# Second PSUM bank for the k and conv-x projections of the second block's layers, with later transposes regrouped

A Trainium2 kernel in raw Bass, reviewed for correctness before it was run.

## The reference

~~~python
import math
import jax, jax.numpy as jnp
from jax import lax
import numpy as np
D_MODEL = 1024
BATCH = 1
SEQ = 512
DEPTH = 1
CHUNK = 64
N_META = 16
N_HEADS = 8
HEAD_DIM = 64
V_HEAD_DIM = 2 * HEAD_DIM
ATT_QK = N_HEADS * 2 * HEAD_DIM
ATT_V = N_HEADS * V_HEAD_DIM
CONV_CH = D_MODEL
CONV_K = 31
D_FF = 2816
FFN_CONV_K = 3
QB = 128
NEG_INF = -1e30
IN_COLS = 2 * ATT_QK + ATT_V + 2 * CONV_CH + 2 * D_MODEL
def _rms(x, w, eps=1e-6):
    xf = x.astype(jnp.float32)
    y = xf * lax.rsqrt(jnp.mean(xf * xf, axis=-1, keepdims=True) + eps)
    return (y * w.astype(jnp.float32)).astype(x.dtype)
def _layernorm(x, w, b, eps=1e-5):
    xf = x.astype(jnp.float32)
    mu = jnp.mean(xf, axis=-1, keepdims=True)
    xc = xf - mu
    y = xc * lax.rsqrt(jnp.mean(xc * xc, axis=-1, keepdims=True) + eps)
    return (y * w.astype(jnp.float32) + b.astype(jnp.float32)).astype(x.dtype)
def _causal_dwconv(x, w, b):
    k, c = w.shape
    y = lax.conv_general_dilated(
        x, w[:, None, :].astype(x.dtype), window_strides=(1,), padding=[(k - 1, 0)],
        dimension_numbers=('NWC', 'WIO', 'NWC'), feature_group_count=c)
    return y + b.astype(x.dtype)
def _diff_attention(q, k, v, lam, cid):
    b, lp = q.shape[0], q.shape[1]
    nblk = lp // QB
    qf = q.astype(jnp.float32) * (HEAD_DIM ** -0.5)
    kf = k.astype(jnp.float32)
    vf = v.astype(jnp.float32)
    def block(i):
        start = i * QB
        qb = lax.dynamic_slice_in_dim(qf, start, QB, axis=1)
        qc = lax.dynamic_slice_in_dim(cid, start, QB, axis=0)
        s = jnp.einsum('bqhmd,bkhmd->bhmqk', qb, kf)
        mask = cid[None, :] <= qc[:, None]
        p = jax.nn.softmax(jnp.where(mask, s, NEG_INF), axis=-1)
        a = p[:, :, 0] - lam * p[:, :, 1]
        return jnp.einsum('bhqk,bkhe->bqhe', a, vf)
    o = lax.map(block, jnp.arange(nblk))
    return jnp.moveaxis(o, 0, 1).reshape(b, lp, N_HEADS, V_HEAD_DIM)
def first_inputs(seed: int = 0) -> dict:
    key = jax.random.key(seed)
    ks = jax.random.split(key, 24)
    f32 = jnp.float32
    nrm = lambda k, shape, scale: (jax.random.normal(k, shape, f32) * scale)
    gain = lambda k, shape: 1.0 + 0.05 * jax.random.normal(k, shape, f32)
    L = DEPTH
    return {
        "x": nrm(ks[0], (BATCH, SEQ, D_MODEL), 1.0),
        "meta_tokens": nrm(ks[1], (N_META, D_MODEL), 0.5),
        "norm_mix_w": gain(ks[2], (L, D_MODEL)),
        "w_in": nrm(ks[3], (L, D_MODEL, IN_COLS), D_MODEL ** -0.5),
        "lambda_q1": nrm(ks[4], (L, HEAD_DIM), 0.1),
        "lambda_k1": nrm(ks[5], (L, HEAD_DIM), 0.1),
        "lambda_q2": nrm(ks[6], (L, HEAD_DIM), 0.1),
        "lambda_k2": nrm(ks[7], (L, HEAD_DIM), 0.1),
        "subln_w": gain(ks[8], (L, V_HEAD_DIM)),
        "conv_dw_w": nrm(ks[9], (L, CONV_K, CONV_CH), CONV_K ** -0.5),
        "conv_dw_b": nrm(ks[10], (L, CONV_CH), 0.02),
        "conv_ln_w": gain(ks[11], (L, CONV_CH)),
        "conv_ln_b": nrm(ks[12], (L, CONV_CH), 0.02),
        "w_conv_out": nrm(ks[13], (L, CONV_CH, D_MODEL), CONV_CH ** -0.5),
        "w_out": nrm(ks[14], (L, D_MODEL, D_MODEL), D_MODEL ** -0.5),
        "norm_ffn_w": gain(ks[15], (L, D_MODEL)),
        "w_up": nrm(ks[16], (L, D_MODEL, 2 * D_FF), D_MODEL ** -0.5),
        "ffn_dw_w": nrm(ks[17], (L, FFN_CONV_K, 2 * D_FF), FFN_CONV_K ** -0.5),
        "ffn_dw_b": nrm(ks[18], (L, 2 * D_FF), 0.02),
        "w_down": nrm(ks[19], (L, D_FF, D_MODEL), D_FF ** -0.5),
        "norm_final_w": gain(ks[20], (D_MODEL,)),
    }
def first_block(x, meta_tokens, norm_mix_w, w_in, lambda_q1, lambda_k1, lambda_q2, lambda_k2,
              subln_w, conv_dw_w, conv_dw_b, conv_ln_w, conv_ln_b, w_conv_out, w_out,
              norm_ffn_w, w_up, ffn_dw_w, ffn_dw_b, w_down, norm_final_w):
    b, s, d = x.shape
    total = s + N_META
    lp = ((total + QB - 1) // QB) * QB
    meta = jnp.broadcast_to(meta_tokens[None].astype(x.dtype), (b, N_META, d))
    h = jnp.concatenate([meta, x], axis=1)
    h = jnp.pad(h, ((0, 0), (0, lp - total), (0, 0)))
    pos = jnp.arange(lp)
    cid = jnp.where(pos < N_META, 0, (pos - N_META) // CHUNK + 1)
    splits = [ATT_QK, 2 * ATT_QK, 2 * ATT_QK + ATT_V,
              2 * ATT_QK + ATT_V + 2 * CONV_CH, 2 * ATT_QK + ATT_V + 2 * CONV_CH + D_MODEL]
    for l in range(DEPTH):
        lambda_init = 0.8 - 0.6 * math.exp(-0.3 * l)
        n = _rms(h, norm_mix_w[l])
        z = n @ w_in[l]
        q, k, v, glu, g_att, g_conv = jnp.split(z, splits, axis=-1)
        lam = (jnp.exp(jnp.sum(lambda_q1[l].astype(jnp.float32) * lambda_k1[l].astype(jnp.float32)))
               - jnp.exp(jnp.sum(lambda_q2[l].astype(jnp.float32) * lambda_k2[l].astype(jnp.float32)))
               + lambda_init)
        q = q.reshape(b, lp, N_HEADS, 2, HEAD_DIM)
        k = k.reshape(b, lp, N_HEADS, 2, HEAD_DIM)
        v = v.reshape(b, lp, N_HEADS, V_HEAD_DIM)
        o = _diff_attention(q, k, v, lam, cid)
        y_att = (_rms(o, subln_w[l]) * (1.0 - lambda_init)).reshape(b, lp, ATT_V).astype(h.dtype)
        u = glu[..., :CONV_CH] * jax.nn.sigmoid(glu[..., CONV_CH:])
        u = _causal_dwconv(u, conv_dw_w[l], conv_dw_b[l])
        u = jax.nn.silu(_layernorm(u, conv_ln_w[l], conv_ln_b[l]))
        y_conv = u @ w_conv_out[l]
        m = jax.nn.sigmoid(g_att) * y_att + jax.nn.sigmoid(g_conv) * y_conv
        h = h + m @ w_out[l]
        n2 = _rms(h, norm_ffn_w[l])
        up = _causal_dwconv(n2 @ w_up[l], ffn_dw_w[l], ffn_dw_b[l])
        gate, val = jnp.split(up, 2, axis=-1)
        h = h + (jax.nn.silu(gate) * val) @ w_down[l]
    out = _rms(h, norm_final_w)
    return out[:, N_META:N_META + s]
DEPTH_2 = 2
EXPAND = 2
D_MIX = EXPAND * D_MODEL
D_CONV = D_MIX // 2
D_RET = D_MIX - D_CONV
CONV_GROUPS = 8
CONV_K_2 = 3
RET_HEADS = 8
RET_HEAD_DIM = D_RET // RET_HEADS
CHUNK_2 = 128
ROPE_BASE = 10000.0
NORM_EPS = 1e-6
IN_COLS_2 = 4 * D_CONV + 4 * D_RET
def rms_norm(x, g, eps=NORM_EPS):
    xf = x.astype(jnp.float32)
    y = xf * lax.rsqrt(jnp.mean(xf * xf, axis=-1, keepdims=True) + eps)
    return (y * g.astype(jnp.float32)).astype(x.dtype)
def rotary_tables(positions):
    half = RET_HEAD_DIM // 2
    inv_freq = 1.0 / (ROPE_BASE ** (jnp.arange(half, dtype=jnp.float32) / half))
    ang = positions.astype(jnp.float32)[..., None] * inv_freq
    return jnp.cos(ang)[:, :, None, :], jnp.sin(ang)[:, :, None, :]
def apply_rotary(x, cos, sin):
    xf = x.astype(jnp.float32)
    x1, x2 = jnp.split(xf, 2, axis=-1)
    return jnp.concatenate([x1 * cos - x2 * sin, x2 * cos + x1 * sin], axis=-1).astype(x.dtype)
def causal_depthwise_conv(u, w):
    c = u.shape[-1]
    return lax.conv_general_dilated(
        u, w.astype(u.dtype)[:, None, :], window_strides=(1,), padding=[(CONV_K_2 - 1, 0)],
        dimension_numbers=("NWC", "WIO", "NWC"), feature_group_count=c)
def retention_chunkwise(q, k, v, log_gamma):
    b, s, h, dh = q.shape
    n = s // CHUNK_2
    q = q.reshape(b, n, CHUNK_2, h, dh)
    k = k.reshape(b, n, CHUNK_2, h, dh) * (dh ** -0.5)
    v = v.reshape(b, n, CHUNK_2, h, dh)
    idx = jnp.arange(CHUNK_2, dtype=jnp.float32)
    diff = idx[:, None] - idx[None, :]
    causal = diff >= 0
    decay = jnp.where(causal[None], jnp.exp(log_gamma[:, None, None] * jnp.where(causal, diff, 0.0)[None]), 0.0)
    scores = jnp.einsum("bnihd,bnjhd->bnhij", q, k).astype(jnp.float32) * decay
    intra = jnp.einsum("bnhij,bnjhe->bnihe", scores, v.astype(jnp.float32))
    k_w = jnp.exp((CHUNK_2 - 1 - idx)[:, None] * log_gamma[None, :])
    kv = jnp.einsum("bnjhd,bnjhe->nbhde", k.astype(jnp.float32) * k_w[:, :, None],
                    v.astype(jnp.float32))
    chunk_decay = jnp.exp(CHUNK_2 * log_gamma)[None, :, None, None]
    def step(state, kv_n):
        return chunk_decay * state + kv_n, state
    init = jnp.zeros((b, h, dh, dh), jnp.float32)
    _, prev = lax.scan(step, init, kv)
    q_w = jnp.exp((idx + 1.0)[:, None] * log_gamma[None, :])
    cross = jnp.einsum("bnihd,nbhde->bnihe", q.astype(jnp.float32) * q_w[:, :, None], prev)
    return (intra + cross).reshape(b, s, h, dh)
def second_inputs(seed: int = 0) -> dict:
    key = jax.random.key(seed)
    kx, kp, kn1, kw1, kc, kw2, kn2 = jax.random.split(key, 7)
    x = jax.random.normal(kx, (BATCH, SEQ, D_MODEL), jnp.float32)
    offsets = jax.random.randint(kp, (BATCH, 1), 0, 1024, dtype=jnp.int32)
    positions = offsets + jnp.arange(SEQ, dtype=jnp.int32)[None, :]
    pre_norm = 1.0 + 0.05 * jax.random.normal(kn1, (DEPTH_2, D_MODEL), jnp.float32)
    w_in = jax.random.normal(kw1, (DEPTH_2, D_MODEL, IN_COLS_2), jnp.float32) * D_MODEL ** -0.5
    conv_w = jax.random.normal(kc, (DEPTH_2, CONV_K_2, D_CONV), jnp.float32) * CONV_K_2 ** -0.5
    w_out = jax.random.normal(kw2, (DEPTH_2, D_MIX, D_MODEL), jnp.float32) * D_MIX ** -0.5
    post_norm = 1.0 + 0.05 * jax.random.normal(kn2, (DEPTH_2, D_MODEL), jnp.float32)
    return {"x": x, "positions": positions, "pre_norm": pre_norm, "w_in": w_in,
            "conv_w": conv_w, "w_out": w_out, "post_norm": post_norm}
def second_block(x, positions, pre_norm, w_in, conv_w, w_out, post_norm):
    b, s, _ = x.shape
    cos, sin = rotary_tables(positions)
    log_gamma = jnp.log1p(-jnp.exp2(-5.0 - jnp.arange(RET_HEADS, dtype=jnp.float32)))
    cuts = [D_CONV, 2 * D_CONV, 3 * D_CONV, 4 * D_CONV,
            4 * D_CONV + D_RET, 4 * D_CONV + 2 * D_RET, 4 * D_CONV + 3 * D_RET]
    for layer in range(DEPTH_2):
        h = rms_norm(x, pre_norm[layer])
        proj = jnp.einsum("bsd,dp->bsp", h, w_in[layer])
        c_b, c_c, c_x, c_z, r_q, r_k, r_v, r_z = jnp.split(proj, cuts, axis=-1)
        y_conv = c_b * causal_depthwise_conv(c_c * c_x, conv_w[layer])
        y_conv = y_conv * jax.nn.silu(c_z)
        q = apply_rotary(r_q.reshape(b, s, RET_HEADS, RET_HEAD_DIM), cos, sin)
        k = apply_rotary(r_k.reshape(b, s, RET_HEADS, RET_HEAD_DIM), cos, sin)
        v = r_v.reshape(b, s, RET_HEADS, RET_HEAD_DIM)
        ret = retention_chunkwise(q, k, v, log_gamma)
        ret = ret * lax.rsqrt(jnp.mean(ret * ret, axis=-1, keepdims=True) + NORM_EPS)
        y_ret = ret.reshape(b, s, D_RET).astype(h.dtype) * jax.nn.silu(r_z)
        mix = jnp.concatenate([y_conv.astype(h.dtype), y_ret], axis=-1)
        out = jnp.einsum("bse,ed->bsd", mix, w_out[layer])
        x = x + rms_norm(out, post_norm[layer]).astype(x.dtype)
    return x
def setup_inputs(seed=0):
    out = dict(first_inputs(seed))
    for name, value in second_inputs(seed + 1).items():
        if name != "x":
            out[name + "_2"] = value
    return out
def reference(
    x, meta_tokens, norm_mix_w, w_in, lambda_q1, lambda_k1, lambda_q2, lambda_k2, subln_w,
    conv_dw_w, conv_dw_b, conv_ln_w, conv_ln_b, w_conv_out, w_out, norm_ffn_w, w_up, ffn_dw_w,
    ffn_dw_b, w_down, norm_final_w, positions_2, pre_norm_2, w_in_2, conv_w_2, w_out_2,
    post_norm_2,
):
    x = first_block(
        x, meta_tokens, norm_mix_w, w_in, lambda_q1, lambda_k1, lambda_q2, lambda_k2, subln_w,
        conv_dw_w, conv_dw_b, conv_ln_w, conv_ln_b, w_conv_out, w_out, norm_ffn_w, w_up,
        ffn_dw_w, ffn_dw_b, w_down, norm_final_w,
    )
    return second_block(
        x, positions_2, pre_norm_2, w_in_2, conv_w_2, w_out_2, post_norm_2,
    )
_drawn_inputs = setup_inputs
def setup_inputs(seed=0):
    import zlib
    import numpy as np
    out = dict(_drawn_inputs(seed))
    spreads = {}
    factors = {'conv_ln_b': 3.718}
    for name, (base, spread) in spreads.items():
        noise = np.random.default_rng([zlib.crc32(name.encode()), seed]).standard_normal(out[name].shape)
        drawn = base * np.exp(spread * noise) if base else spread * noise
        out[name] = __import__('jax').numpy.asarray(drawn.astype(out[name].dtype))
    for name, factor in factors.items():
        out[name] = (out[name] * factor).astype(out[name].dtype)
    return out
~~~

## The kernel before

This version passed the check below.

Parts that the change does not touch are left out, as marked.

~~~python
import concourse.bass as bass
from concourse import mybir
from contextlib import ExitStack
P = 128
D = 1024
KT = D // P
SEQ = 512
META = 16
T1 = META + SEQ
ROW = 576
LOW = 256
HIGH = T1 - LOW
CW = 256
NQT = SEQ // P
HD = 64
CHUNK = 64
TAPS = 31
PAD = TAPS - 1
DFF = 2816
FT = DFF // P
FTAPS = 3
FPAD = FTAPS - 1
LAYERS = 2
RH = 8
LAMBDA_INIT = 0.2
NEG = -1e30
TWO_PI = 6.283185307179586
# ... lines 28 to 30 left out
ROUND = 12582912.0
PI_MAX = 3.1415925
B_GLU, B_ATT, B_CO, B_WO, B_FF, B_LAY = 0, 4, 14, 16, 18, 35
LAY_B = 20
LAY_F = 36
FF_B = 6
C_DW, C_FW = 0, 256
C_FB = C_FW + 132
C_SUB = C_FB + 44
C_V = 512
V_CB, V_LW, V_LB, V_MIX, V_FFN, V_PRE, V_ADD = [C_V + 8 * n for n in range(6)] + [C_V + 56]
C_C2 = C_V + 80
ST_MIX, ST_HEADS, ST_LN, ST_FFN, ST_LAY = 0, 1, 5, 6, 7
LAY_ST = 6
LAY_BC = 2
ST_END = ST_LAY + LAYERS * LAY_ST
BC_END = ST_LAY + LAYERS * LAY_BC
KINDS = [None, 0, 1, 2, 3]
UNITS = 10
SM_STEPS = 2 * (2 + 3 * 3 + 7)
G_TAPS = 10
A_TAPS = TAPS - G_TAPS
def build(nc, io, out):
    fp32, f32r, i32 = mybir.dt.float32, mybir.dt.float32r, mybir.dt.int32
    ALU, ACT, AX = mybir.AluOpType, mybir.ActivationFunctionType, mybir.AxisListType
# ... lines 56 to 64 left out
    with ctx:
        def sb(name, shape, dt=fp32, at=None):
            return (at or ctx).enter_context(nc.sbuf_tensor(name, shape, dt))
        def sem(name):
            return ctx.enter_context(nc.semaphore(name))
# ... lines 70 to 146 left out
        acc = [ctx.enter_context(nc.psum_tensor(f"acc{j}", [P, 2, 512], fp32)) for j in range(2)]
        sc = ctx.enter_context(nc.psum_tensor("sc", [P, 2, 512], fp32))
        tr = ctx.enter_context(nc.psum_tensor("tr", [P, 2, 512], fp32))
# ... lines 150 to 237 left out
        def _(pool):
# ... lines 239 to 271 left out
            power(ST_FFN, 5)
            pool.memset(z[:, :, 0:FPAD], 0.0).then_inc(s["pads_done"], 1)
            for half in range(2):
                for jj in range(2):
                    pool.wait_ge(evac[jj], 2 * B_LAY - 1 + 2 * half)
                pool.memset(h[:, half * 4:half * 4 + 4, META:], 0.0).then_inc(s["h_zero"], 1)
            with pool.Fori(0, LAYERS) as l:
                power(l * LAY_ST + ST_LAY, 4)
                power(l * LAY_ST + ST_LAY + 1, 4)
                pool.wait_ge(s["st_pow"], l * LAY_ST + ST_LAY + 2)
                for hh in range(2):
                    pool.tensor_tensor(pp2[:, 4 * hh:4 * hh + 4], pw[:, 0:4], pw[:, 0:4], ALU.mult).then_inc(s["pp"], 1)
                    pool.tensor_copy(pp[:, 4 * hh:4 * hh + 4], pw[:, 0:4]).then_inc(s["pp"], 1)
                with pool.Fori(0, 4) as i:
                    pool.wait_ge(s["st_var"], l * LAY_ST + i + ST_LAY + 3)
                    pool.tensor_tensor(pw[:, 0:8], var[:, 0:8], minus_half[:, 0:8], ALU.pow).then_inc(s["pwh"], 1)
                    pool.wait_ge(s["pwh"], l * 4 + i + 1)
                    pool.wait_ge(s["pp"], l * 4 + 4)
                    pool.tensor_tensor(pw[:, 0:8], pw[:, 0:8], pp[:, :], ALU.mult).then_inc(s["st_pow"], 1)
            power(ST_END, 4)
        @block.tensor
        def _(pe):
            def tile(j, jj, f, b, x_hi_, x_lo_, width, kt=KT, k0=0, start=True, stop=True,
                     ready=None, part=None):
                ks = range(kt) if part is None else part
                if ks[0] == 0:
                    if jj == 0:
                        pe.wait_ge(lo_full[j], b + 1)
                    if start:
                        pe.wait_ge(evac[jj], f + 1)
                pieces = [(0, 0, width, 0)] if width <= 512 else [(0, 0, LOW, 512 - LOW), (1, LOW, HIGH, 0)]
                for k in ks:
                    if ready is not None:
                        pe.wait_ge(s[ready[0]], ready[1] + k + 1)
                    passes = ((w_hi, x_lo_), (w_hi, x_hi_), (w_lo, x_hi_))
                    for p, (w, x) in enumerate(passes):
                        for bank, c, n, at_ in pieces:
                            last = pe.matmul(acc[jj][:, bank, at_:at_ + n], w[j][:, k, jj * P:(jj + 1) * P],
                                             x[:, k0 + k, c:c + n],
                                             start=start and k == 0 and p == 0,
                                             stop=stop and k == kt - 1 and p == 2)
                return last
            def steps_in_turn(kt):
                return [(jj, [k]) for k in range(5) for jj in range(2)] + [(0, range(5, kt)), (1, range(5, kt))]
            def steps_last_late(kt):
                return [(jj, ks) for ks in (range(kt - 2), range(kt - 2, kt)) for jj in range(2)]
            def chunk(j, b, f, x_hi_, x_lo_, width, kt=KT, ready=None, steps=None):
                for jj, ks in steps(kt) if steps else ((0, range(kt)), (1, range(kt))):
                    last = tile(j, jj, f, b, x_hi_, x_lo_, width, kt, ready=None if jj else ready, part=ks)
                    if ks[-1] == kt - 1:
                        last.then_inc(acc_full[jj], 1)
            def token_sums(r, srcs, last_col):
                blocks = [q * P for q in range(NQT)] + ([last_col] if last_col else [])
# ... lines 325 to 376 left out
            with pe.Fori(0, 4) as i:
                b1 = i * 2 + B_ATT + 1
                f1 = i * 4 + 2 * B_ATT + 2
                def v_block(q):
# ... lines 381 to 391 left out
                    if q >= NQT - 1:
                        last.then_inc(acc_full[jj], 1)
                done = [0]
                def fill(n):
                    for x in range(done[0], done[0] + n):
                        c, jj, k = x // (2 * KT), x // KT % 2, x % KT
                        last = tile((1, 0, 1)[c], jj, f1 + 1 + c, b1 + (c + 1) // 2, n_hi, n_lo, T1, part=[k])
                        if k == KT - 1:
                            last.then_inc(acc_full[jj], 1)
                    done[0] += n
                unit0 = i * UNITS
                def scores(uu):
# ... lines 404 to 426 left out
                    last.then_inc(s["s_full"], 1)
                def turn(uu):
                    kind = KINDS[uu % 5]
                    a = e[:, uu % 2, 0]
# ... lines 431 to 486 left out
            def g_conv(a, b):
                for x in range(a, b):
                    j, jj, k = x // (2 * KT), x // KT % 2, x % KT
                    last = tile(j, jj, 2 * B_CO - 2 + j, B_CO - 1, n_hi, n_lo, T1, part=[k])
                    if k == KT - 1:
                        last.then_inc(acc_full[jj], 1)
            pe.wait_ge(s["rb_full"], ST_HEADS + 4)
            pe.wait_ge(s["mean_all"], KT + 1)
# ... lines 495 to 522 left out
            def feed_forward(b0, f0, g0, n, kt):
# ... lines 524 to 527 left out
                with pe.Fori(0, 2) as i:
                    for j in range(2):
                        chunk(j, i + (b0 + n), i * 2 + (f0 + 2 * n) + j, m_hi, m_lo, SEQ, kt,
                              ready=("gl_full", g0) if j == 0 else None, steps=None if j else steps_last_late)
            with pe.Fori(0, 2) as g:
                feed_forward(g * FF_B + B_FF, g * (2 * FF_B) + 2 * B_FF, g * KT, 4, KT)
            pe.wait_ge(s["pos_f"], 1)
            pe.matmul(sc[:, 0, 0:SEQ], ones[0:1, 0:1].to_broadcast([1, P]), sin[0:1, :], start=True,
                      stop=True).then_inc(s["pos_full"], 1)
            feed_forward(B_FF + 2 * FF_B, 2 * (B_FF + 2 * FF_B), 2 * KT, 3, FT - 2 * KT)
            pe.wait_ge(s["pos_done"], 1)
            with pe.Fori(0, LAYERS) as l:
                b_l = l * LAY_B + B_LAY
                f_l = l * LAY_F + 2 * B_LAY
                st_l = l * LAY_ST + ST_LAY
                bc_l = l * LAY_BC + ST_LAY
                pe.wait_ge(s["ss_full"], l * (2 * KT) + 3 * KT)
                token_sums(None, [ssum], 0)
                broadcast(st_l, [tr], 0)
                tile(0, 0, f_l, b_l, s_hi, s_lo, SEQ, ready=("n_full", l * KT + 2 * KT)).then_inc(acc_full[0], 1)
                tile(0, 1, f_l, b_l, s_hi, s_lo, SEQ, part=range(0, 6))
                pe.wait_ge(s["ss_full"], l * (2 * KT) + 4 * KT)
                token_sums(None, [ssum], 0)
                tile(0, 1, f_l, b_l, s_hi, s_lo, SEQ, part=range(6, KT)).then_inc(acc_full[1], 1)
                tile(1, 0, f_l + 1, b_l, s_hi, s_lo, SEQ).then_inc(acc_full[0], 1)
                broadcast(st_l + 1, [tr], 0)
                tile(1, 1, f_l + 1, b_l, s_hi, s_lo, SEQ).then_inc(acc_full[1], 1)
                with pe.Fori(0, 4) as i:
                    b1, f1 = b_l + i * 2, f_l + i * 4
                    hd0 = l * 8 + i * 2
                    pe.wait_ge(lo_full[0], b1 + 2)
                    for q in range(NQT):
                        jj = q // 2
                        if q % 2 == 0:
                            pe.wait_ge(evac[jj], f1 + 3)
                        for k in range(KT):
                            for p, (x, w) in enumerate(((s_lo, w_hi), (s_hi, w_hi), (s_hi, w_lo))):
                                last = pe.matmul(acc[jj][:, 0, (q % 2) * CW:(q % 2 + 1) * CW],
                                                 x[:, k, q * P:(q + 1) * P], w[0][:, k, :],
                                                 start=k == 0 and p == 0, stop=k == KT - 1 and p == 2)
                        if q % 2:
                            last.then_inc(acc_full[jj], 1)
                    def z_steps(a, b):
                        for x in range(a, b):
                            last = tile(1, x // KT, f1 + 3, b1 + 1, s_hi, s_lo, SEQ, part=[x % KT])
                            if x % KT == KT - 1:
                                last.then_inc(acc_full[x // KT], 1)
                    def scores_t(hh):
                        if hh == 0:
                            pe.wait_ge(s["qk_full"], l * 16 + i * 4 + 4)
                            pe.wait_ge(s["rb_full"], bc_l + 2)
                        else:
                            pe.wait_ge(s["st_full"], hd0 + 1)
                        for kb in range(NQT):
                            w = SEQ - kb * P
                            dst = scores_at(kb)
                            last = pe.matmul(dst, rk[:, hh, kb * P:(kb + 1) * P], rq[:, hh, kb * P:SEQ],
                                             start=True, stop=True)
                        last.then_inc(s["st_psum"], 1)
                    def retain(hh):
# ... lines 588 to 592 left out
                        for q in range(NQT):
                            for kb in range(q + 1):
                                c = st_at(kb) + (q - kb) * P
                                last = pe.matmul(dst[:, q * P:(q + 1) * P], st[:, c:c + P],
                                                 rv[:, kb, hh * P:(hh + 1) * P], start=kb == 0, stop=kb == q)
                        last.then_inc(s["ro_psum"], 1)
                    def turn(hh):
                        pe.wait_ge(s["retm"], hd0 + hh + 1)
                        for q in range(NQT):
                            last = pe.transpose(sc[:, hh, q * P:(q + 1) * P], rq[:, hh, q * P:(q + 1) * P], ident[:, :])
                        last.then_inc(s["turned"], 1)
                    scores_t(0)
                    z_steps(0, 4)
                    scores_t(1)
                    retain(0)
                    z_steps(4, 8)
                    retain(1)
                    z_steps(8, 16)
                    for jj in range(2):
                        tile(0, jj, f1 + 4, b1 + 2, s_hi, s_lo, SEQ).then_inc(acc_full[jj], 1)
                        turn(jj)
                    chunk(1, b1 + 2, f1 + 5, s_hi, s_lo, SEQ)
                with pe.Fori(0, 3) as i:
                    b1, f1 = b_l + i * 2 + 9, f_l + i * 4 + 18
                    for n in range(4):
                        chunk(n % 2, b1 + n // 2, f1 + n, s_hi, s_lo, SEQ)
                for n in range(2):
                    chunk(n, b_l + 15, f_l + 30 + n, s_hi, s_lo, SEQ)
                with pe.Fori(0, 4) as i:
                    b1, f1 = b_l + i + 16, f_l + i + 32
                    for jj, ks in steps_last_late(KT):
                        last = tile(0, jj, f1, b1, x_hi, x_lo, SEQ, stop=False,
                                    ready=("c_done", l * 8) if jj == 0 else None, part=ks)
                    last.then_inc(s["wo_half"], 1)
                    for jj in range(2):
                        tile(1, jj, f1, b1, x_hi, x_lo, SEQ, k0=8, start=False,
                             ready=("ret_done", l * 8) if jj == 0 else None).then_inc(acc_full[jj], 1)
            pe.wait_ge(s["ss_full"], (2 * LAYERS + 3) * KT)
            token_sums(None, [ssum], 0)
            pe.wait_ge(s["obw"], KT)
            pe.wait_ge(s["st_var"], ST_END + 1)
            for q in range(NQT):
                if q >= 2:
                    pe.wait_ge(s["o_cp"], q - 1)
                for dst, src, c in ((tr if q % 2 else acc[0], ob, 0), (sc if q % 2 else acc[1], h, META)):
                    for t in range(KT):
                        last = pe.transpose(dst[:, t // 4, (t % 4) * P:(t % 4 + 1) * P],
                                            src[:, t, c + q * P:c + (q + 1) * P], ident[:, :])
                last.then_inc(s["o_tr"], 1)
# ... lines 642 to 646 left out
        def _(act):
            def hi(j, b, wait):
                act.wait_ge(raw_full[j], b * 16 + 16)
                if wait is not None:
                    act.wait_ge(wait[0], wait[1])
                act.activation(w_hi[j][:, :, :], raw[j][:, :, :], ACT.Copy).then_inc(hi_full[j], 1)
            def hi_for(j, b, f):
                hi(j, b, (acc_full[1], f - 1))
            def copy_tile(jj, f, dst, func=ACT.Copy, scale=1.0, src=None):
                act.wait_ge(acc_full[jj], f + 1)
                act.activation(dst, pair(acc[jj]) if src is None else src, func, scale=scale).then_inc(evac[jj], 1)
            def square(n, t, src, wait, j=None, width=T1, first=False):
                act.wait_ge(wait[0], wait[1])
                if not first:
                    act.wait_ge(s["ss_full"], n + t - 1)
                act.activation(sq[:, t % 2 if j is None else j, 0:width], src, ACT.Square).then_inc(s["sq_full"], 1)
            def rstd(r, srcs, meta):
                act.wait_ge(s["st_bc"], r + 1)
# ... lines 665 to 668 left out
                last.then_inc(s["rb_full"], 1)
            def round_n(idx, width):
                for t in range(KT):
                    act.wait_ge(s["nf_full"], idx + (t + 1))
                    act.activation(n_hi[:, t, 0:width], nf[:, t % 2, 0:width], ACT.Copy).then_inc(s["nh_full"], 1)
            for n, name in enumerate(("lambda_q1", "lambda_k1", "lambda_q2", "lambda_k2")):
                act.dma_start(lam4[:, n * HD:(n + 1) * HD], io[name]).then_inc(s["ld_small"], 16)
            for q in range(NQT + 1):
                c, n = (META + q * P, P) if q < NQT else (0, META)
# ... lines 678 to 797 left out
            with act.Fori(0, 2) as i:
                for j in range(2):
                    f = i * 2 + 2 * B_CO + j
                    hi_for(1 - j, i + B_CO + j, f + 1)
                    for jj in range(2):
                        t = i * 4 + 2 * j + jj
                        act.wait_ge(s["m_full"], t + 1)
                        act.activation(one(m_hi[:, ds(t, 1), 0:T1]), nf[:, jj, :], ACT.Copy).then_inc(s["mh_full"], 1)
            def squares_of_h(i, b, f, n, nxt=True, src=h, width=T1):
                for j in range(2):
                    if j == 0 or nxt:
                        hi_for(1 - j, b + j, f + j + 1)
                    for jj in range(2):
                        t = i * 4 + 2 * j + jj
                        act.wait_ge(evac[jj], f + j + 2)
                        act.wait_ge(s["ss_full"], t + (n - 1))
                        act.activation(sq[:, jj, 0:width], one(src[:, ds(t, 1), :]), ACT.Square).then_inc(s["sq_full"], 1)
            with act.Fori(0, 2) as i:
                squares_of_h(i, i + B_WO, i * 2 + 2 * B_WO, KT)
            rstd(ST_FFN, [tr], 1)
            act.dma_start(cos[0:1, :].bitcast(i32), io["positions_2"]).then_inc(s["ld_pos"], 16)
            round_n(KT, T1)
            def up(b0, f0, g0, n):
                with act.Fori(0, n) as i:
# ... lines 822 to 836 left out
                    for jj in range(2):
                        act.wait_ge(s["g_full"], tl + jj + 1)
                        act.activation(one(m_hi[:, ds(i * 2 + jj, 1), 0:SEQ]), nf[:, jj, 0:SEQ], ACT.Copy).then_inc(s["gh_full"], 1)
            with act.Fori(0, 2) as g:
                b_g = g * FF_B + B_FF
# ... lines 842 to 849 left out
            act.wait_ge(s["trig_s"], 1)
            act.activation(cos[:, :], cos[:, :], ACT.Sin).then_inc(s["trig_done"], 1)
            act.activation(sin[:, :], sin[:, :], ACT.Sin, scale=freq[:, 1:2]).then_inc(s["trig_done"], 1)
            with act.Fori(0, LAYERS) as l:
                b_l = l * LAY_B + B_LAY
# ... lines 855 to 867 left out
                with act.Fori(0, 4) as i:
# ... lines 869 to 885 left out
                    for jj in range(2):
                        act.wait_ge(evac[jj], f1 + 5)
                        act.activation(rk[:, jj, :], rk[:, jj, :], ACT.Silu).then_inc(s["z_silu"], 1)
                    hi_for(1, b1 + 2, f1 + 5)
                    for hh in range(2):
# ... lines 891 to 911 left out
                def project(i, nxt=True):
# ... lines 913 to 915 left out
                    for jj in range(2):
                        act.wait_ge(acc_full[jj], f1 + 1)
                        act.wait_ge(s["ss_full"], l * (2 * KT) + i * 2 + (4 * KT + jj - 1))
                        act.activation(one(ob[:, ds(i * 2 + jj, 1), :]), acc[jj][:, 0, :], ACT.Copy)
                        act.activation(sq[:, jj, 0:SEQ], acc[jj][:, 0, :], ACT.Square).then_inc(evac[jj], 1)
                    if nxt:
                        hi(1, b1 + 1, (acc_full[1], f1 + 1))
# ... lines 923 to 933 left out
        def _(dve):
# ... lines 935 to 938 left out
            def start_sum(n):
                dve.memset(ssum[:, :], 0.0).then_inc(s["ss_zero"], 1)
            def add_square(n, t, wait, j, width=T1):
                dve.wait_ge(wait[0], wait[1])
                dve.wait_ge(s["ss_zero"], ss_now[0])
# ... lines 944 to 948 left out
            def mean_square(r, cols, scale, eps):
                dve.wait_ge(s["st_sum"], r + 1)
                dve.tensor_scalar(var[:, 0:cols], sc[:, 0, 0:cols], scale, eps, ALU.mult,
                                  ALU.add).then_inc(s["st_var"], 1)
            def normalise(r, idx, weight, c0, width):
                dve.wait_ge(s["rb_full"], r + 1)
                def rest(t):
                    dve.wait_ge(s["nh_full"], idx + (t + 1))
                    dve.tensor_tensor(n_lo[:, t, 0:width], nf[:, t % 2, 0:width],
                                      n_hi[:, t, 0:width].bitcast(fp32), ALU.subtract).then_inc(s["n_full"], 1)
                for t in range(KT):
                    if t >= 2:
# ... lines 961 to 994 left out
            normalise(ST_MIX, 0, lambda t: column(V_MIX + t), 0, T1)
            def tap(t, k, before, first=False):
                src = one(u[:, ds(t, 1), k:k + T1])
                dst = one(y[:, ds(t, 1), :])
                w = par[:, ds(t + (C_DW + 8 * k), 1)]
                if before is not None:
                    dve.wait_ge(s["conv"], before)
                if first:
                    dve.tensor_scalar(dst, src, w, par[:, ds(t + V_CB, 1)], ALU.mult, ALU.add).then_inc(s["conv"], 1)
                else:
                    dve.scalar_tensor_tensor(out=dst, in0=src, scalar=w, in1=dst, op0=ALU.mult,
# ... lines 1006 to 1022 left out
            def glu(i, taps):
# ... lines 1024 to 1032 left out
                for jj in range(2):
                    dve.wait_ge(acc_full[jj], f + 2)
                    dve.tensor_tensor(one(u[:, ds(i * 2 + jj, 1), PAD:]), pair(acc[jj]), sq[:, jj, :],
                                      ALU.mult).then_inc(evac[jj], 1)
# ... lines 1037 to 1138 left out
            for t in range(KT):
                if t >= 2:
                    dve.wait_ge(s["su_full"], t - 1)
                dve.tensor_tensor(nf[:, t % 2, :], y[:, t, :], rb[:, 0, :], ALU.mult).then_inc(s["t_full"], 1)
                if t:
                    rest_u(t - 1)
# ... lines 1145 to 1147 left out
            with dve.Fori(0, 2) as i:
                for j in range(2):
                    f = i * 2 + 2 * B_CO + j
                    lo(1 - j, i + B_CO + j)
                    for jj in range(2):
                        t = i * 4 + 2 * j + jj
                        dve.wait_ge(acc_full[jj], f + 1)
                        dve.scalar_tensor_tensor(out=nf[:, jj, :], in0=one(ga[:, ds(t, 1), :]), scalar=1.0,
                                                 in1=pair(acc[jj]), op0=ALU.add, op1=ALU.mult).then_inc(evac[jj], 1)
                        dve.wait_ge(evac[jj], f + 2)
                        dve.scalar_tensor_tensor(out=nf[:, jj, :], in0=nf[:, jj, :], scalar=0.5,
# ... lines 1159 to 1164 left out
            def add_to_h(i, b, f, n=None, nxt=True, c0=0):
                for j in range(2):
                    if j == 0 or nxt:
                        lo(1 - j, b + j)
                    for jj in range(2):
                        h_t = one(h[:, ds(i * 4 + 2 * j + jj, 1), c0:])
                        dve.wait_ge(acc_full[jj], f + j + 1)
                        dve.tensor_tensor(h_t, acc[jj][:, 0, :] if c0 else pair(acc[jj]), h_t, ALU.add).then_inc(evac[jj], 1)
                    if n is not None:
                        for jj in range(2):
# ... lines 1175 to 1183 left out
            def up(b0, g0, n):
                with dve.Fori(0, n) as i:
# ... lines 1186 to 1198 left out
                    for jj in range(2):
                        dve.wait_ge(s["ffs_full"], tl + jj + 1)
                        dve.wait_ge(s["ff"], tl * 4 + 7 + jj)
                        dve.tensor_tensor(nf[:, jj, 0:SEQ], zy[:, jj, META:], zy[:, 2 + jj, META:], ALU.mult).then_inc(s["g_full"], 1)
                    for jj in range(2):
                        dve.wait_ge(s["gh_full"], tl + jj + 1)
# ... lines 1205 to 1214 left out
            dve.wait_ge(s["ld_pos"], 16)
            dve.tensor_copy(sin[0:1, :], cos[0:1, :].bitcast(i32)).then_inc(s["pos_f"], 1)
            dve.wait_ge(s["pos_full"], 1)
            ang, kk = decay[:, 0, :], decay[:, 1, :]
# ... lines 1219 to 1239 left out
            for i in range(2):
                for j in range(2):
# ... lines 1242 to 1244 left out
                    for jj in range(2):
                        t = i * 4 + 2 * j + jj
                        dve.wait_ge(acc_full[jj], f + j + 1)
                        dve.tensor_tensor(ob[:, t, :], acc[jj][:, 0, :], h[:, t, META:], ALU.add).then_inc(evac[jj], 1)
                    for jj in range(2):
                        t = i * 4 + 2 * j + jj
                        add_square(2 * KT, t, (s["sq_full"], t + 2 * KT + 1), jj, width=SEQ)
            dve.wait_ge(s["trig_done"], 2)
            with dve.Fori(0, LAYERS) as l:
# ... lines 1254 to 1263 left out
                for t in range(KT + 2):
                    if t < KT:
                        if t >= 2:
                            dve.wait_ge(s["h_full"], l * KT + (t - 1))
                        dve.scalar_tensor_tensor(out=nf[:, t % 2, 0:SEQ], in0=ob[:, t, :],
                                                 scalar=par[:, ds(l * 8 + (V_ADD + t), 1)], in1=rb[:, 0, 0:SEQ],
                                                 op0=ALU.mult, op1=ALU.mult).then_inc(s["post"], 1)
                    if 1 <= t <= KT:
                        dve.wait_ge(s["post"], l * KT + t)
                        dve.tensor_tensor(h[:, t - 1, META:], h[:, t - 1, META:], nf[:, (t - 1) % 2, 0:SEQ],
                                          ALU.add).then_inc(s["h_full"], 1)
                    if t >= 2:
                        dve.wait_ge(s["nh_full"], l * KT + (2 * KT + t - 1))
                        dve.scalar_tensor_tensor(out=s_lo[:, t - 2, :], in0=h[:, t - 2, META:],
                                                 scalar=par[:, ds(l * 8 + (V_PRE + t - 2), 1)],
                                                 in1=s_hi[:, t - 2, :].bitcast(fp32), op0=ALU.mult,
                                                 op1=ALU.subtract).then_inc(s["n_full"], 1)
                for t in range(KT):
                    dve.wait_ge(s["sq_full"], l * KT + (3 * KT + t + 1))
                    dve.wait_ge(s["ss_zero"], l * 2 + 4)
                    dve.wait_ge(s["ss_full"], ss_l + t)
                    dve.tensor_tensor(ssum[:, 0:SEQ], ssum[:, 0:SEQ], sq[:, t % 2, 0:SEQ], ALU.add).then_inc(s["ss_full"], 1)
                mean_square(bc_l + 1, 4, 1.0 / D, 1e-6)
                lo(1, b_l)
                with dve.Fori(0, 4) as i:
                    b1, f1 = b_l + i * 2, f_l + i * 4
                    hd0 = l * 8 + i * 2
                    def rotate(jj, f, dst, before):
                        x, t2 = acc[jj], nf[:, jj, 0:SEQ]
                        if before is not None:
                            dve.wait_ge(s["qk_full"], before)
                        dve.wait_ge(acc_full[jj], f + 1)
                        dve.tensor_tensor(t2[HD:P], x[0:HD, 0, :], sin[0:HD, :], ALU.mult)
                        dve.tensor_tensor(t2[0:HD], x[HD:P, 0, :], sin[HD:P, :], ALU.mult)
                        dve.tensor_tensor(dst[:, jj, :], x[:, 0, :], cos[:, :], ALU.mult).then_inc(evac[jj], 1)
                        dve.wait_ge(evac[jj], f + 2)
                        dve.tensor_tensor(dst[:, jj, :], dst[:, jj, :], t2, ALU.add).then_inc(s["qk_full"], 1)
                    def decays(hh):
                        dve.wait_ge(s["st_psum"], hd0 + hh + 1)
                        if hh == 0:
                            dve.wait_ge(s["ld_decay"], l * 64 + i * 16 + 16)
                        else:
                            dve.wait_ge(s["ro_psum"], hd0 + 1)
                        c = 0
                        for kb in range(NQT):
                            w = SEQ - kb * P
                            src = scores_at(kb)
                            last = dve.scalar_tensor_tensor(out=st[:, c:c + w], in0=src, scalar=pp2[:, kb:kb + 1],
                                                            in1=decay[:, hh, 0:w], op0=ALU.mult, op1=ALU.mult)
                            c += w
                        last.then_inc(s["st_full"], 1)
                    for jj in range(2):
                        rotate(jj, f1, rq, None)
                    lo(0, b1 + 1)
                    for jj in range(2):
                        rotate(jj, f1 + 1, rk, l * 16 + i * 4 + jj + 1)
                    lo(1, b1 + 1)
                    def scale_z(jj):
                        dve.wait_ge(acc_full[jj], f1 + 4)
                        dve.tensor_tensor(rk[:, jj, :], acc[jj][:, 0, :], rp[:, :], ALU.mult).then_inc(evac[jj], 1)
                    dve.wait_ge(s["pp"], l * 4 + 4)
                    decays(0)
                    decays(1)
                    lo(0, b1 + 2)
                    dve.wait_ge(s["rb_full"], bc_l + 2)
                    scale_z(0)
                    dve.wait_ge(s["ret"], hd0 + 2)
                    dve.tensor_tensor(head_ms[:, :], es[:, :, :].rearrange("p a n -> p (a n)"), pp2[:, :],
                                      ALU.mult).then_inc(s["hv"], 1)
                    dve.wait_ge(s["hv"], l * 4 + i + 1)
                    dve.tensor_scalar(var[:, 0:8], head_ms[:, :], 1.0 / P, 1e-6, ALU.mult, ALU.add).then_inc(s["st_var"], 1)
                    scale_z(1)
                    dve.wait_ge(s["st_pow"], st_l + i + 3)
                    for hh in range(2):
                        dve.tensor_tensor(rq[:, hh, :].rearrange("p (q n) -> p q n", n=P),
                                          ret_at(hh).rearrange("p (q n) -> p q n", n=P),
                                          pw[:, 4 * hh:4 * hh + 4].rearrange("p (q o) -> p q o", o=1).to_broadcast([P, NQT, P]),
                                          ALU.mult).then_inc(s["retm"], 1)
                    lo(1, b1 + 2)
                    for jj in range(2):
                        dve.wait_ge(s["z_silu"], hd0 + jj + 1)
                        dve.wait_ge(s["turned"], hd0 + jj + 1)
                        dve.tensor_tensor(nf[:, jj, 0:SEQ], sc[:, jj, :], rk[:, jj, :], ALU.mult).then_inc(s["ret_full"], 1)
                    for jj in range(2):
                        x_t = ds(i * 2 + 8 + jj, 1)
                        dve.wait_ge(s["reth_full"], hd0 + jj + 1)
                        dve.tensor_tensor(one(x_lo[:, x_t, :]), nf[:, jj, 0:SEQ], one(x_hi[:, x_t, :]).bitcast(fp32),
                                          ALU.subtract).then_inc(s["ret_done"], 1)
                    dve.wait_ge(s["ret_done"], hd0 + 2)
                start_sum(0)
                dve.memset(cp[:, :, 0:FPAD], 0.0).then_inc(s["cpad"], 1)
                dve.tensor_tensor(rb[:, 0, 0:SEQ], rp[:, :], rp[:, :], ALU.mult).then_inc(s["rp2"], 1)
                with dve.Fori(0, 4) as i:
                    b1, f1 = b_l + i * 2 + 8, f_l + i * 4 + 16
                    tc = l * 8 + i * 2
                    dve.wait_ge(s["rp2"], l + 1)
                    for jj in range(2):
                        dve.wait_ge(acc_full[jj], f1 + 1)
                        dve.tensor_tensor(cc[:, jj, :], acc[jj][:, 0, :], rb[:, 0, 0:SEQ], ALU.mult).then_inc(evac[jj], 1)
                    lo(0, b1 + 1)
                    for jj in range(2):
                        dve.wait_ge(evac[jj], f1 + 2)
                        dve.wait_ge(acc_full[jj], f1 + 2)
                        dve.tensor_tensor(cp[:, jj, FPAD:], acc[jj][:, 0, :], cc[:, jj, :], ALU.mult).then_inc(evac[jj], 1)
                    for k in (1, 0):
                        for jj in range(2):
                            if k == 1:
                                dve.wait_ge(s["cy0_full"], tc + jj + 1)
                            else:
                                dve.wait_ge(s["cconv"], tc * 2 + jj + 1)
                            dve.scalar_tensor_tensor(out=cy[:, jj, :], in0=cp[:, jj, k:k + SEQ],
                                                     scalar=par[:, ds(l * 24 + i * 2 + (C_C2 + 8 * k + jj), 1)],
                                                     in1=cy[:, jj, :], op0=ALU.mult, op1=ALU.add).then_inc(s["cconv"], 1)
                    lo(1, b1 + 1)
                    for jj in range(2):
                        dve.wait_ge(acc_full[jj], f1 + 3)
                        dve.wait_ge(s["cconv"], tc * 2 + 3 + jj)
                        dve.tensor_tensor(cy[:, jj, :], acc[jj][:, 0, :], cy[:, jj, :], ALU.mult).then_inc(evac[jj], 1)
                    for jj in range(2):
                        dve.wait_ge(evac[jj], f1 + 4)
                        dve.tensor_tensor(cy[:, jj, :], cy[:, jj, :], rp[:, :], ALU.mult).then_inc(s["cbr"], 1)
                    lo(0, b1 + 2)
                    for jj in range(2):
                        dve.wait_ge(acc_full[jj], f1 + 4)
                        dve.tensor_tensor(cz[:, jj, :], acc[jj][:, 0, :], rp[:, :], ALU.mult).then_inc(evac[jj], 1)
                    for jj in range(2):
                        dve.wait_ge(s["cz_silu"], tc + jj + 1)
                        dve.tensor_tensor(nf[:, jj, 0:SEQ], cy[:, jj, :], cz[:, jj, :], ALU.mult).then_inc(s["cm_full"], 1)
                    lo(1, b1 + 2)
                    for jj in range(2):
# ... lines 1394 to 1419 left out
            for q in range(NQT):
                dve.wait_ge(s["o_sc"], q + 1)
                rows_q = outs[:, q % 2, :].rearrange("p (a n) -> p a n", a=2)
                dve.tensor_tensor(rows_q, rows_q, (sc if q % 2 else acc[1])[:, :, :], ALU.add).then_inc(s["o_cp"], 1)
NAMES = ["x", "meta_tokens", "norm_mix_w", "w_in", "lambda_q1", "lambda_k1", "lambda_q2", "lambda_k2", "subln_w",
         "conv_dw_w", "conv_dw_b", "conv_ln_w", "conv_ln_b", "w_conv_out", "w_out", "norm_ffn_w", "w_up", "ffn_dw_w",
         "ffn_dw_b", "w_down", "norm_final_w", "positions_2", "pre_norm_2", "w_in_2", "conv_w_2", "w_out_2",
         "post_norm_2"]
def constants():
# ... lines 1429 to 1431 left out
    freq = np.stack([np.tile(inv, 2), np.repeat(np.float32([1.0, -1.0]), half)], axis=1)
# ... lines 1433 to 1436 left out
def kernel(**inputs):
# ... lines 1438 to 1443 left out
    for name, value in given.items():
        a = np.ascontiguousarray(value)
        arrays[f"in_{name}"] = a
        io[name] = nc.dram_tensor(f"in_{name}", a.shape, mybir.dt.from_np(a.dtype), kind="ExternalInput").ap()
    out = nc.dram_tensor("out_0", (1, SEQ, D), mybir.dt.float32, kind="ExternalOutput").ap()
# ... lines 1449 to 1452 left out
~~~

## The change

In each layer of the second block, every projection tile used bank 0 of `acc[jj]`, so TensorE had to wait until the previous tile had been evacuated. The change puts the k tile of each retention pair and the `c_x` tile of each conv pair into bank 1. TensorE can then fill them while VectorE still reads bank 0. The v block now waits only for q's evacuation, and both transposes of the retained heads now stand ahead of the second half of the next q projection, where before only the first did.

~~~diff
--- before.py
+++ after.py
@@ -291,16 +291,16 @@
             power(ST_END, 4)
         @block.tensor
         def _(pe):
             def tile(j, jj, f, b, x_hi_, x_lo_, width, kt=KT, k0=0, start=True, stop=True,
-                     ready=None, part=None):
+                     ready=None, part=None, bank=0):
                 ks = range(kt) if part is None else part
                 if ks[0] == 0:
                     if jj == 0:
                         pe.wait_ge(lo_full[j], b + 1)
-                    if start:
+                    if start and not bank:
                         pe.wait_ge(evac[jj], f + 1)
-                pieces = [(0, 0, width, 0)] if width <= 512 else [(0, 0, LOW, 512 - LOW), (1, LOW, HIGH, 0)]
+                pieces = [(bank, 0, width, 0)] if width <= 512 else [(0, 0, LOW, 512 - LOW), (1, LOW, HIGH, 0)]
                 for k in ks:
                     if ready is not None:
                         pe.wait_ge(s[ready[0]], ready[1] + k + 1)
                     passes = ((w_hi, x_lo_), (w_hi, x_hi_), (w_lo, x_hi_))
@@ -548,19 +548,19 @@
                 tile(0, 1, f_l, b_l, s_hi, s_lo, SEQ, part=range(0, 6))
                 pe.wait_ge(s["ss_full"], l * (2 * KT) + 4 * KT)
                 token_sums(None, [ssum], 0)
                 tile(0, 1, f_l, b_l, s_hi, s_lo, SEQ, part=range(6, KT)).then_inc(acc_full[1], 1)
-                tile(1, 0, f_l + 1, b_l, s_hi, s_lo, SEQ).then_inc(acc_full[0], 1)
+                tile(1, 0, f_l + 1, b_l, s_hi, s_lo, SEQ, bank=1).then_inc(acc_full[0], 1)
                 broadcast(st_l + 1, [tr], 0)
-                tile(1, 1, f_l + 1, b_l, s_hi, s_lo, SEQ).then_inc(acc_full[1], 1)
+                tile(1, 1, f_l + 1, b_l, s_hi, s_lo, SEQ, bank=1).then_inc(acc_full[1], 1)
                 with pe.Fori(0, 4) as i:
                     b1, f1 = b_l + i * 2, f_l + i * 4
                     hd0 = l * 8 + i * 2
                     pe.wait_ge(lo_full[0], b1 + 2)
                     for q in range(NQT):
                         jj = q // 2
                         if q % 2 == 0:
-                            pe.wait_ge(evac[jj], f1 + 3)
+                            pe.wait_ge(evac[jj], f1 + 2)
                         for k in range(KT):
                             for p, (x, w) in enumerate(((s_lo, w_hi), (s_hi, w_hi), (s_hi, w_lo))):
                                 last = pe.matmul(acc[jj][:, 0, (q % 2) * CW:(q % 2 + 1) * CW],
                                                  x[:, k, q * P:(q + 1) * P], w[0][:, k, :],
@@ -609,14 +609,19 @@
                     retain(1)
                     z_steps(8, 16)
                     for jj in range(2):
                         tile(0, jj, f1 + 4, b1 + 2, s_hi, s_lo, SEQ).then_inc(acc_full[jj], 1)
-                        turn(jj)
-                    chunk(1, b1 + 2, f1 + 5, s_hi, s_lo, SEQ)
+                        if jj == 0:
+                            turn(0)
+                            turn(1)
+                    for jj in range(2):
+                        tile(1, jj, f1 + 5, b1 + 2, s_hi, s_lo, SEQ, bank=1).then_inc(acc_full[jj], 1)
                 with pe.Fori(0, 3) as i:
                     b1, f1 = b_l + i * 2 + 9, f_l + i * 4 + 18
-                    for n in range(4):
+                    for n in range(3):
                         chunk(n % 2, b1 + n // 2, f1 + n, s_hi, s_lo, SEQ)
+                    for jj in range(2):
+                        tile(1, jj, f1 + 3, b1 + 1, s_hi, s_lo, SEQ, bank=1).then_inc(acc_full[jj], 1)
                 for n in range(2):
                     chunk(n, b_l + 15, f_l + 30 + n, s_hi, s_lo, SEQ)
                 with pe.Fori(0, 4) as i:
                     b1, f1 = b_l + i + 16, f_l + i + 32
@@ -1287,16 +1292,16 @@
                 lo(1, b_l)
                 with dve.Fori(0, 4) as i:
                     b1, f1 = b_l + i * 2, f_l + i * 4
                     hd0 = l * 8 + i * 2
-                    def rotate(jj, f, dst, before):
-                        x, t2 = acc[jj], nf[:, jj, 0:SEQ]
+                    def rotate(jj, f, dst, before, bank):
+                        x, t2 = acc[jj][:, bank, :], nf[:, jj, 0:SEQ]
                         if before is not None:
                             dve.wait_ge(s["qk_full"], before)
                         dve.wait_ge(acc_full[jj], f + 1)
-                        dve.tensor_tensor(t2[HD:P], x[0:HD, 0, :], sin[0:HD, :], ALU.mult)
-                        dve.tensor_tensor(t2[0:HD], x[HD:P, 0, :], sin[HD:P, :], ALU.mult)
-                        dve.tensor_tensor(dst[:, jj, :], x[:, 0, :], cos[:, :], ALU.mult).then_inc(evac[jj], 1)
+                        dve.tensor_tensor(t2[HD:P], x[0:HD], sin[0:HD, :], ALU.mult)
+                        dve.tensor_tensor(t2[0:HD], x[HD:P], sin[HD:P, :], ALU.mult)
+                        dve.tensor_tensor(dst[:, jj, :], x[:, :], cos[:, :], ALU.mult).then_inc(evac[jj], 1)
                         dve.wait_ge(evac[jj], f + 2)
                         dve.tensor_tensor(dst[:, jj, :], dst[:, jj, :], t2, ALU.add).then_inc(s["qk_full"], 1)
                     def decays(hh):
                         dve.wait_ge(s["st_psum"], hd0 + hh + 1)
@@ -1312,12 +1317,12 @@
                                                             in1=decay[:, hh, 0:w], op0=ALU.mult, op1=ALU.mult)
                             c += w
                         last.then_inc(s["st_full"], 1)
                     for jj in range(2):
-                        rotate(jj, f1, rq, None)
+                        rotate(jj, f1, rq, None, 0)
                     lo(0, b1 + 1)
                     for jj in range(2):
-                        rotate(jj, f1 + 1, rk, l * 16 + i * 4 + jj + 1)
+                        rotate(jj, f1 + 1, rk, l * 16 + i * 4 + jj + 1, 1)
                     lo(1, b1 + 1)
                     def scale_z(jj):
                         dve.wait_ge(acc_full[jj], f1 + 4)
                         dve.tensor_tensor(rk[:, jj, :], acc[jj][:, 0, :], rp[:, :], ALU.mult).then_inc(evac[jj], 1)
@@ -1363,9 +1368,9 @@
                     lo(0, b1 + 1)
                     for jj in range(2):
                         dve.wait_ge(evac[jj], f1 + 2)
                         dve.wait_ge(acc_full[jj], f1 + 2)
-                        dve.tensor_tensor(cp[:, jj, FPAD:], acc[jj][:, 0, :], cc[:, jj, :], ALU.mult).then_inc(evac[jj], 1)
+                        dve.tensor_tensor(cp[:, jj, FPAD:], acc[jj][:, 1, :], cc[:, jj, :], ALU.mult).then_inc(evac[jj], 1)
                     for k in (1, 0):
                         for jj in range(2):
                             if k == 1:
                                 dve.wait_ge(s["cy0_full"], tc + jj + 1)
~~~

## The check

The check is the build for the chip, then a run in the instruction-level simulator with its race detector on. The run must end, and the outputs must be finite and agree with the reference within bounds. The ways it can end:

A. it passes
B. a data race: two accesses to the same memory (SBUF, PSUM or DRAM) that nothing orders, a PSUM bank conflict among them
C. a semaphore race: a wait that different increments can meet, or an increment or clear that is not ordered with a wait and can change what the wait sees
D. deadlock or hang: instructions wait on each other for ever, whether the build finds the cycle, the simulator stops, or the run times out
E. NaN or inf turns up in an output or on the way
F. wrong values: finite, but they differ from the reference by more than the check allows
G. a read of memory that was never written or still holds another tile's data, or an access out of bounds
H. the build refuses the kernel: no space, an operand or instruction that the hardware rules do not allow, or a check of the builder such as low-precision accumulation
I. the chip stops the program with an error

## The review, before the run

**Bank and tile indices.** Retention uses q = f1, k = f1+1, v = f1+2, z = f1+3. Bank-1 tiles are f_l+1 before the loop and f1+5 inside it, giving f_l+1, 5, 9, 13 for k and f_l+17 for the first conv pair. The conv PE loop adds f_l+21, 25, 29. VectorE reads bank 1 in `rotate(jj, f1 + 1, rk, ..., 1)` and in the `cp` product at f_l+17+4i. Writers and readers match.

**Reuse of bank 1.** A bank-1 tile skips its `evac` wait, so an earlier wait must cover it.
- f_l+1 follows q's `evac[jj] >= f_l+1` on both halves, so every older tile is evacuated.
- f1+5 follows z's wait `evac[jj] >= f1+4`. That count needs both k's and v's evacuation, in either order.
- Conv tile 21 follows tile 18's wait for 19, which is tile 17's evacuation. Tiles 25 and 29 repeat this.

**PSUM collisions.** `acc` is [P, 2, 512] fp32, one 2 KiB bank per middle index. PE in one bank with VectorE or ScalarE in the other is allowed by the Trainium skill's "PSUM — Partial Sum Buffer". `start` clears bits only in its own bank.

**Turn order.** `turn(1)` needs `retm` = hd0+2. That needs `scale_z(1)` and `st_pow`, neither of which depends on the delayed `tile(0, 1, f1 + 4, ...)`. There is no cycle. The next rotation writes `rq` only after VectorE has waited for `turned`.

**Acc_full and lo_full.** PE alone increments `acc_full`, once per half and tile in the same order. The new tile pairs expand to what `chunk` did.

**Evac, conv loop.** All four evacuations per trip are VectorE's, in program order. `evac[jj] >= f1+2` has one possible source.

**Evac, retention loop: least trust.** Each trip adds four to `evac[jj]`. VectorE supplies q, k and z (two `rotate` calls and `scale_z`). The VectorE loop has no read of v and GpSimd cannot read PSUM, so ScalarE copies v to `rv` in the elided lines, most likely through `copy_tile`, whose only wait is `acc_full[jj] >= f1+3`.

Before the change, v's fill waited `evac[jj] >= f1+3`, which was k's evacuation. VectorE's k increment therefore always preceded ScalarE's v increment. The fill now waits for f1+2, q's evacuation only. The block's `lo_full[0] >= b1+2` comes from `lo(0, b1 + 1)`, which VectorE issues before it rotates k. Nothing visible orders k's increment against v's.

With `evac[jj]` at f1+2, two increments can produce f1+3: VectorE's cosine product for k, or ScalarE's copy of v. `rotate` for k then executes `dve.wait_ge(evac[jj], f + 2)` with f = f1+1, exactly f1+3, to be sure its own product into `dst` has landed before the add reads it. If v's increment arrives first, that wait passes without the product. Per the skill's "VectorE: DVE Perf Modes", the pipeline drain does not make such a same-engine read-after-write safe.

By timing k normally wins. It needs three 512-column VectorE operations per half, while v needs 48 matmuls of 256 columns per half. Values would probably be right in the run, but a detector that looks at ordering should report the wait as ambiguous. It arises on the first trip of layer 0.

An elided ScalarE wait on `qk_full` before the v copy would save it. The old code had no need for one. The weight waits in `hi_for` go through `acc_full` and `raw_full`; they do not supply it either.

**Other.** The slices `x[0:HD]` and `x[HD:P]` keep their former shapes and partitions. `rv` is rewritten only after a later PE completion, so the preceding `retain` is done. Arithmetic is unchanged, and nothing unwritten is read.

Chances: A 17%, B 10%, C 67%, D 2%, E 0%, F 2%, G 1%, H 1%, I 0%.
Forecast: C.

## The result

The version failed with a semaphore race.

~~~text
SemaphoreRace: Activation (I-5498) increments semaphore 108:evac0 from 73 to 74 and is not ordered after DVE (I-8298)'s wait for it >= 73, which can be met by DVE (I-8294) (incremented it to 73) and also by this update: on hardware the wait may pass after either.
~~~

## The repair

A later version passed the same check. Against the failing version:

~~~diff
--- before.py
+++ after.py
@@ -553,19 +553,19 @@
                 broadcast(st_l + 1, [tr], 0)
                 tile(1, 1, f_l + 1, b_l, s_hi, s_lo, SEQ, bank=1).then_inc(acc_full[1], 1)
                 with pe.Fori(0, 4) as i:
                     b1, f1 = b_l + i * 2, f_l + i * 4
                     hd0 = l * 8 + i * 2
                     pe.wait_ge(lo_full[0], b1 + 2)
                     for q in range(NQT):
                         jj = q // 2
                         if q % 2 == 0:
-                            pe.wait_ge(evac[jj], f1 + 2)
+                            pe.wait_ge(evac[jj], f1 + 3)
                         for k in range(KT):
                             for p, (x, w) in enumerate(((s_lo, w_hi), (s_hi, w_hi), (s_hi, w_lo))):
                                 last = pe.matmul(acc[jj][:, 0, (q % 2) * CW:(q % 2 + 1) * CW],
                                                  x[:, k, q * P:(q + 1) * P], w[0][:, k, :],
                                                  start=k == 0 and p == 0, stop=k == KT - 1 and p == 2)
                         if q % 2:
                             last.then_inc(acc_full[jj], 1)
                     def z_steps(a, b):
                         for x in range(a, b):
~~~

## Why

**The lines.** The change moved k, tile f1+1, to bank 1 and lowered the v block's fill wait from `pe.wait_ge(evac[jj], f1 + 3)` to `pe.wait_ge(evac[jj], f1 + 2)`. In `rotate`, VectorE still relies on the count of its own product: `dve.wait_ge(evac[jj], f + 2)` follows the cosine product that carries `.then_inc(evac[jj], 1)`.

**The arithmetic.** `B_LAY` is 35, so in layer 0 `f_l` is 70, and in the first trip of the retention loop f1 is also 70. The waits show that `evac[jj]` stands one above the tile number when a tile may be filled, because `tile` waits for `f + 1`. It therefore stands at 71 before q, 72 after q is evacuated, 73 after k, 74 after v and 75 after z.

For k, `rotate` is called with f = f1+1 = 71, so its wait on `evac[jj]` is for 73. That is the wait `>= 73` in the message. The VectorE instruction that "incremented it to 73" is k's cosine product. The ScalarE update "from 73 to 74" is v's evacuation. Its line is left out, but the count and the engine leave no other tile.

**The order.** After the change, PE may fill v once `evac[jj]` is 72 and `lo_full[0]` has reached b1+2. VectorE issues `lo(0, b1 + 1)` before it rotates k, so neither condition includes k's evacuation. ScalarE evacuates v in lines left out; the message shows that nothing there orders its increment after VectorE's wait.

From 72, either VectorE's k increment or ScalarE's v increment can produce 73. In the run VectorE came first, but nothing forces that. If ScalarE came first, VectorE's wait would pass on v's count while its own product might still be in flight, and the add could read `dst[:, jj, :]` too early.

Before the change this could not happen. PE's wait for 73 stood before v's matmuls, so v's increment could only follow k's.

**The repair.** Its single changed line restores `pe.wait_ge(evac[jj], f1 + 3)`. v's matmuls now start after 73, and v's own increment comes only after those matmuls. Only k's increment can then produce 73, and ScalarE's can only produce 74.

This cures the race: the ordering that the wait in `rotate` needs exists again, and the wait itself is unchanged. The loop over q applies the wait to both halves, so `evac[1]` is covered as well. The message names only `evac0`; by the code printed, `evac[1]` had the same gap.

The rest of the change remains in the version that passed: `bank=1`, the `bank` argument of `rotate`, the bank-1 `c_x` tile and the regrouped `turn` calls. None of it caused the failure. k can still be filled while q is read, and what the repair gives up is starting v before k is evacuated.

**Not settled.** Whether the failing version's values would have agreed with the reference is not shown. Giving v's evacuation its own semaphore might have kept the earlier start of v; not run.

## On a chip

It could do harm, though only if v's copy finishes before k's cosine product; VectorE could then add into `rk` before that product has fully landed, giving wrong k values with no error. That a same-engine read-after-write without a semaphore can read stale data is measured in the Trainium skill's "VectorE: DVE Perf Modes". How likely that order is on a chip is not shown, and the run had VectorE first.

## The review in hindsight

The review chose the right letter and named the mechanism before the run. The deciding step was to ask which engine makes each of the four increments per trip, and then what the lowered wait had been doing besides guarding the bank: "VectorE's k increment therefore always preceded ScalarE's v increment." It then found the wait that depended on this, the one at f1+3 in `rotate`, and closed the other candidate ordering by noting that `lo(0, b1 + 1)` is issued before k is rotated.

The tool's numbers agree: 73 is f1+3 on the first trip of layer 0, with VectorE's product and ScalarE's copy as the two sources. That ScalarE evacuates v was inferred from the missing VectorE read and from GpSimd having no PSUM access, and the message bears it out. The review also kept apart the likely order in time and the order that is guaranteed, which is the difference the detector reports. No flaw in it bears on the result.

## What to carry to other kernels

A wait that guards a buffer may also keep the increments of two engines on one shared semaphore in order. When a tile moves to another bank and its wait is lowered, list which engine makes each increment, and check every wait on that semaphore for a threshold that two unordered increments could now reach. Include an engine's wait for its own increment: once another engine can supply the count, that wait no longer shows that the engine's own write has landed. That the expected order usually wins by timing does not satisfy the race detector.
